# A change to a kernel

A Trainium2 kernel in Tile for eight cores. Each change is traced through the code before it is run; then its result is given, and at the end why.

## The inputs

From the reference program:

~~~python
D_MODEL = 1024
BATCH = 1
SEQ = 512
DEPTH = 1
N_BRANCH = 4
BRANCH_WIDTH = 512
EPS = 1e-6
Q_BLOCK = 128
GM_GROUPS = 4
GM_CHUNK = 128
GM_GROUP_DIM = BRANCH_WIDTH // GM_GROUPS
DSA_HEADS = 4
DSA_HEAD_DIM = BRANCH_WIDTH // DSA_HEADS
DSA_LATENT = 128
IDX_HEADS = 4
IDX_DIM = 64
TOPK_MAX = 256
CONV_WIDTH = 3
FOX_HEADS = 4
FOX_HEAD_DIM = BRANCH_WIDTH // FOX_HEADS
W = BRANCH_WIDTH
IN_SPLITS = (
    W, W, W,
    W, DSA_LATENT, IDX_HEADS * IDX_DIM, IDX_DIM, IDX_HEADS, W,
    W, W, W, W,
    W, W, W, FOX_HEADS, W,
    N_BRANCH * D_MODEL,
)
IN_WIDTH = sum(IN_SPLITS)
kernel_name = "hybrid_parallel_gated_mixers"
_drawn_inputs = setup_float32
def setup_float32(seed: int = 0) -> dict:
    key = jax.random.key(0)
    ks = jax.random.split(key, 16)
    f32 = jnp.float32
    nrm = lambda k, shp, sc: jax.random.normal(k, shp, f32) * sc
    return {
        'x': nrm(ks[0], (BATCH, SEQ, D_MODEL), 1.0),
        'norm_g': 1.0 + nrm(ks[1], (DEPTH, D_MODEL), 0.05),
        'w_in': nrm(ks[2], (DEPTH, D_MODEL, IN_WIDTH), D_MODEL ** -0.5),
        'gm_ln_g': 1.0 + nrm(ks[3], (DEPTH, W), 0.05),
        'gm_ln_b': nrm(ks[4], (DEPTH, W), 0.02),
        'gm_w_s': nrm(ks[5], (DEPTH, GM_GROUPS, GM_CHUNK, GM_CHUNK), GM_CHUNK ** -0.5),
        'gm_b_s': 1.0 + nrm(ks[6], (DEPTH, GM_GROUPS, GM_CHUNK), 0.1),
        'dsa_kv_g': 1.0 + nrm(ks[7], (DEPTH, DSA_LATENT), 0.05),
        'dsa_w_uk': nrm(ks[8], (DEPTH, DSA_HEADS, DSA_LATENT, DSA_HEAD_DIM), DSA_LATENT ** -0.5),
        'dsa_w_uv': nrm(ks[9], (DEPTH, DSA_HEADS, DSA_LATENT, DSA_HEAD_DIM), DSA_LATENT ** -0.5),
        'conv_w': nrm(ks[10], (DEPTH, CONV_WIDTH, W), CONV_WIDTH ** -0.5),
        'fox_b_f': jax.random.uniform(ks[11], (DEPTH, FOX_HEADS), f32, minval=1.0, maxval=4.0),
        'w_branch': nrm(ks[12], (DEPTH, N_BRANCH, W, D_MODEL), W ** -0.5),
        'w_out': nrm(ks[13], (DEPTH, D_MODEL, D_MODEL), 0.5 * D_MODEL ** -0.5),
        'final_g': 1.0 + nrm(ks[14], (D_MODEL,), 0.05),
    }
def setup_float32(seed=0):
    import zlib
    import numpy as np
    out = dict(_drawn_inputs(seed))
    spreads = {}
    factors = {'gm_ln_g': 8.0, 'gm_ln_b': 51.332, 'gm_b_s': 3.536, 'dsa_kv_g': 8.0, 'fox_b_f': 29.088}
    for name, (base, spread) in spreads.items():
        noise = np.random.default_rng([zlib.crc32(name.encode()), seed]).standard_normal(out[name].shape)
        drawn = base * np.exp(spread * noise) if base else spread * noise
        out[name] = __import__('jax').numpy.asarray(drawn.astype(out[name].dtype))
    for name, factor in factors.items():
        out[name] = (out[name] * factor).astype(out[name].dtype)
    return out
def setup_inputs():
    return {k: jnp.asarray(v).astype(jnp.bfloat16) for k, v in setup_float32(0).items()}
~~~

## The kernel

This version passes the check below. Parts that the changes do not touch are left out, as marked.

~~~python
from concourse import mybir
import concourse.bass as bass
import numpy as np
from concourse.libnrt import PhysicalAddress, get_dma_mask_from_physical, physical_to_logical_core_id
BF = mybir.dt.bfloat16
F32 = mybir.dt.float32
F32R = mybir.dt.float32r
I16 = mybir.dt.int16
AF = mybir.ActivationFunctionType
ALU = mybir.AluOpType
GROUPS = [list(range(8))]
BIG = 2.0 ** 100
# ... lines 13 to 24 left out
def _chip_cores(arm, node):
    cores = range(arm % 128 // 8 * 8, arm % 128 // 8 * 8 + 8)
    return {physical_to_logical_core_id(k, node) % 8: k for k in cores}
def _positions():
    i = np.arange(128)
    pos = np.zeros((8, 128, 3), np.float32)
    for r in range(8):
        pos[r, :, 0] = 64 * r + i % 64
        for qt in range(2):
            pos[r, :, 1 + qt] = 256 * qt + 64 * (i // 32) + 32 * (r // 4) + i % 32
    return pos
def kernel(tc, ins, outs):
# ... lines 37 to 41 left out
    E = mybir.EngineType
    with tc.sbuf_pool(name="sb", bufs=1) as pool, tc.psum_pool(name="ps", bufs=1) as pp, tc.manual_schedule(
        engines={E.PE, E.Activation, E.DVE, E.Pool, E.SP}
    ):
        def T(name, shape, dt=BF, tag=None, bufs=1):
            if tag is None:
                return pool.tile(shape, dt, name=name)
            return pool.tile(shape, dt, name=name, tag=tag, bufs=bufs)
# ... lines 50 to 53 left out
        def pj(name, shape=(128, 512), dt=F32):
            return P(name, shape, dt, "pj", 3)
# ... lines 56 to 81 left out
        for a in range(2):
            v.tensor_tensor(out=i2t[:, a, :], in0=ident[:, 0:64], in1=ident[:, 64:128], op=ALU.add)
# ... lines 84 to 88 left out
        pid = nc.sync.partition_id()
        h_i = pid % 4
        p_i = pid // 4
        vpid = nc.vector.partition_id()
        vp = vpid // 4
        pos = T("pos", [128, 3], F32)
        load(pos[:], pos_d[bass.ds(pid, 1), :, :].rearrange("a p c -> (a p) c"))
        def wtile(name, n):
            return T(name, [128, 8, n])
        def wload(w, expr, n):
            load(w[:], win[:, :, bass.ds(expr, n)])
        w_dk = T("w_dk", [128, 8, 128], BF, "wka", 1)
        wload(w_dk, 5572 + h_i * 128, 128)
# ... lines 102 to 115 left out
        lsx = T("lsx", [128, 8], F32)
        g.memset(lsx[:], 0.0)
# ... lines 118 to 121 left out
        trit = T("trit", [128, 128], F32)
        tri = trit[:]
        g.memset(tri, 1.0)
        g.affine_select(out=tri, in_=tri, pattern=[[1, 128]], compare_op=ALU.is_ge, fill=0.0, base=0, channel_multiplier=-1)
        kidx = T("kidx", [128, 512], F32)
        g.iota(kidx[:], pattern=[[1, 512]], base=0, channel_multiplier=0, allow_small_or_imprecise_dtypes=True)
        hall = [T("hall%d" % i, [128, 4, 8, 64]) for i in range(2)]
        tall = T("tall", [128, 2, 512])
        zq_r = T("zq_r", [128, 8, 2, 64])
        c_r = T("c_r", [128, 8, 2, 66])
        g_r = T("g_r", [128, 8, 4, 64])
        st_r = T("st_r", [128, 8, 2, 6], F32)
        ya_r = T("ya_r", [128, 8, 64])
        yas = T("yas", [128, 8, 64])
# ... lines 136 to 143 stand in the diff
                cc.wait_inc(cc.sems[i], 16, acquire=[tile[:]])
            warm_p = br("warm_p")
            for i in range(6):
# ... lines 147 to 152 stand in the diff
            ms_p = sm("ms_p", (128, 1))
            t.matmul(ms_p[:], lhsT=i2, rhs=ssq[:], start=True, stop=True)
            ms = T("ms", [128, 1], F32)
            v.tensor_scalar(out=ms[:], in0=ms_p[:], scalar1=1.0 / 1024, scalar2=1e-6, op0=ALU.mult, op1=ALU.add)
            rstd = T("rstd", [128, 1], F32)
            g.tensor_tensor(out=rstd[:], in0=ms[:], in1=mhalf[:, 0:1], op=ALU.pow)
            ng_p = at("ng_p", (128, 8), BF)
            t.transpose(ng_p[:], ng8[:], identb[0:8, 0:8])
            norm_g = T("norm_g", [128, 8])
            v.tensor_copy(out=norm_g[:], in_=ng_p[:])
            xr_p = pj("xr_p", (128, 4, 2, 64), BF)
            for j in range(4):
                t.transpose(xr_p[:, j].rearrange("p a b -> p (a b)"), x_hr[:, 128 * j:128 * j + 128], identb[:])
            xs = T("xs", [128, 512])
            v.tensor_scalar(out=xs[:], in0=x_hr[:], scalar1=rstd[:], scalar2=None, op0=ALU.mult)
            xg = F2("xg", (128, 8, 64))
            v.tensor_tensor(
                out=xg[:].rearrange("p (a j) f -> p a j f", a=2), in0=xr_p[:].rearrange("p j a f -> p a j f"),
                in1=norm_g[:].rearrange("p (a j) -> p a j", a=2).unsqueeze(3).to_broadcast([128, 2, 4, 64]), op=ALU.mult)
            hi = T("hi", [128, 8, 64])
            lo = T("lo", [128, 8, 64])
            s.copy(out=hi[:], in_=xg[:])
            for i in range(2):
                t.matmul(warm_p[:], lhsT=warm[:, 0:128], rhs=warm[:], start=True, stop=True)
            xt_p = pj("xt_p", (128, 4, 2, 64), BF)
            for j in range(4):
                t.transpose(xt_p[:, j].rearrange("p a b -> p (a b)"), xs[:, 128 * j:128 * j + 128], identb[:])
            for i in range(2):
                t.matmul(warm_p[:], lhsT=warm[:, 0:128], rhs=warm[:], start=True, stop=True)
            hown = [T("hown%d" % i, [128, 4, 64]) for i in range(2)]
            for hf in range(2):
                v.tensor_tensor(
                    out=hown[hf][:], in0=xt_p[:, :, hf, :],
                    in1=norm_g[:, 4 * hf:4 * hf + 4].unsqueeze(2).to_broadcast([128, 4, 64]), op=ALU.mult)
                cc.remote_dma_broadcast_einops(
                    hall[hf][:].rearrange("p k r f -> p (k r f)"), hown[hf][:].rearrange("p k f -> p (k f)"),
                    remote_sem=cc.sems[hf], repeat="R p (j f) -> S p (j R f)", sizes=dict(f=64))
            for hf in range(2):
                recv(hf, hall[hf])
# ... lines 192 to 197 stand in the diff
            def mm_sp(x, o, c0, n, start, stop):
                for k in range(8):
                    t.matmul(o, lhsT=x[:, k, :], rhs=w_sp[k // 4][:, k % 4, c0:c0 + n], start=start and k == 0, stop=stop and k == 7)
            mm_sp(hi, c_ps[:], 0, 128, True, True)
            mm_sp(hi, ki_p[:], 384, 68, True, False)
            mm_sp(hi, q_p[:], 128, 256, True, False)
            mm_sp(lo, ki_p[:], 384, 68, False, True)
            mm_sp(lo, q_p[:], 128, 256, False, True)
            cj = T("cj", [64, 128])
            cs = T("cs", [64, 1], F32)
            s.activation(out=cj[:], in_=c_ps[:], func=AF.Square, scale=rstd[0:64, :], accum_out=cs[:])
            cms = T("cms", [64, 1], F32)
            g.tensor_scalar(out=cms[:], in0=cs[:], scalar1=1.0 / 128, scalar2=1e-6, op0=ALU.mult, op1=ALU.add)
            crs = T("crs", [64, 1], F32)
# ... lines 212 to 214 left out
            def q4(ap):
                return ap.rearrange("p (h f) -> p h f", h=4).unsqueeze(2).to_broadcast([64, 4, 2, 64])
# ... lines 217 to 225 left out
            v.tensor_copy(out=tin[:, 128:192], in_=kif[:])
            v.scalar_tensor_tensor(out=wab[:], in0=wsb[:], scalar=-1.0, in1=wsb[:], op0=ALU.mult, op1=ALU.max)
            v.tensor_tensor(out=tin[:, 192:256], in0=kif[:], in1=tin[:, 128:192], op=ALU.subtract)
            qw = T("qw", [64, 256], F32)
            v.tensor_tensor(
                out=qw[:].rearrange("p (h f) -> p h f", h=4), in0=q_p[:].rearrange("p (h f) -> p h f", h=4),
                in1=wab[:].unsqueeze(2).to_broadcast([64, 4, 64]), op=ALU.mult)
            tt_p = sm("tt_p", (128, 10, 64), BF)
            for j in (0, 1):
                t.transpose(tt_p[:, j, :], tin[:, 128 * j:128 * j + 128], identb[0:64, 0:64])
            tsend = T("tsend", [128, 2, 64])
            v.tensor_copy(out=tsend[:], in_=tt_p[:, 0:2, :])
            cc.remote_dma_broadcast_einops(
                tall[:].rearrange("p x s -> p (x s)"), tsend[:].rearrange("p x f -> p (x f)"),
# ... lines 240 to 261 stand in the diff
            wload(w_av, 512 + h_i * 128, 128)
            w_dq = wtile("w_dq", 128)
            wload(w_dq, 5060 + h_i * 128, 128)
            bff = T("bff", [128, 1])
            load(bff[:], ins["fox_b_f"][0].partition_broadcast(128))
            w_g = [T("w_g%d" % i, [128, 8, 256]) for i in range(2)]
            gws = T("gws", [128, 128])
            load(gws[:], ins["gm_w_s"][0, 0])
            gbs = T("gbs", [1, 128])
            load(gbs[:], ins["gm_b_s"][0])
            lng = T("lng", [128, 128])
            load(lng[:], ins["gm_ln_g"][0].partition_broadcast(128))
            lnb = T("lnb", [128, 128])
            load(lnb[:], ins["gm_ln_b"][0].partition_broadcast(128))
            w_c = wtile("w_c", 256)
            wload(w_g[0], 7112 + pid * 512, 256)
            wload(w_g[1], 7368 + pid * 512, 256)
            w_zq = wtile("w_zq", 256)
            wload(w_zq, 1024 + pid * 256 + p_i * 452 + ((pid // 2) % 2) * p_i * 3588, 256)
            wload(w_c, 3012 + pid * 256, 256)
            w_au = T("w_au", [128, 8, 128], BF, "wka", 1)
            wload(w_au, h_i * 128, 128)
            v.tensor_tensor(out=q5(tin[:, 768:1280]), in0=q4(qw[:]), in1=q5(tin[:, 256:768]), op=ALU.subtract)
            for j in range(2, 6):
                t.transpose(tt_p[:, j, :], tin[:, 128 * j:128 * j + 128], identb[0:64, 0:64])
            mm_kd(0)
            for j in range(6, 10):
                t.transpose(tt_p[:, j, :], tin[:, 128 * j:128 * j + 128], identb[0:64, 0:64])
            mm_kd(4)
            qiT = T("qiT", [128, 8, 64])
            v.tensor_copy(out=qiT[:], in_=tt_p[:, 2:10, :])
            wsel = T("wsel", [128, 2], F32)
            for i in range(2):
                v.tensor_scalar(out=wsel[64 * i:64 * i + 64, :], in0=wsb[:, 2 * i:2 * i + 2], scalar1=0.0, scalar2=2.0, op0=ALU.is_ge, op1=ALU.mult)
# ... lines 296 to 305 stand in the diff
                    for j in range(2):
                        t.matmul(dots[i][64 * j:64 * j + 64, :], lhsT=qiT[:, 4 * l + 2 * j + i, :], rhs=tall[:, 1, :], start=l == 0, stop=l == 1)
            sw = T("sw", [128, 2, 2, 512])
# ... lines 309 to 327 stand in the diff
            v.tensor_reduce(out=mx[:], in_=s0[:], axis=mybir.AxisListType.X, op=ALU.max, apply_absolute_value=True)
            v.tensor_scalar(out=mx[:], in0=mx[:], scalar1=1e-30, scalar2=1.0 / 32000, op0=ALU.max, op1=ALU.mult)
            inv = T("inv", [128, 1], F32)
            v.reciprocal(out=inv[:], in_=mx[:])
# ... lines 332 to 341 stand in the diff
            def op(eng, name, deps=()):
                def reg(fn):
                    queues[eng].append((name, tuple(deps), fn))
                    return fn
                return reg
            def flush():
                while any(queues.values()):
                    moved = False
                    for e in queues:
                        while queues[e] and all(d in done for d in queues[e][0][1]):
                            nm, _, fn = queues[e].pop(0)
                            fn()
                            done.add(nm)
                            moved = True
                    assert moved, {e: q[0][:2] for e, q in queues.items() if q}
            zf = zq_r[:].rearrange("p r b f -> p (r b) f")
            cf = c_r[:].rearrange("p r b f -> p (r b) f")
            gf = g_r[:].rearrange("p r b f -> p (r b f)").rearrange("p (n j f) -> p n j f", n=4, j=8)
            vas = F2("vas", (128, 2, 128))
# ... lines 361 to 363 left out
            ls, pre = lsx[:, 0:4], lsx[:, 4:8]
# ... lines 365 to 410 left out
            def _():
                p = R["va"] = pj("va_p", (128, 2, 128))
                for c in range(2):
                    mm8(p[:, c, :], lambda k: rows_a(k, 128 * c, 128), lambda k: w_av[:, k, :])
            def pe_proj(name, w, off):
                @op("PE", name)
                def _():
                    p = R[name] = pj(name + "_p")
                    mm8(p[:], lambda k: w[:, k, off:off + 128], H)
            def pe_half(name, w, rows):
                @op("PE", name)
                def _():
                    p = R[name] = pj(name + "_p", (128, 256))
# ... lines 424 to 426 left out
            pe_half("qd", w_dq, rows_d)
            pe_half("ua", w_au, lambda k: rows_a(k, 0, 256))
            @op("PE", "cum", ["lsx"])
# ... lines 430 to 434 left out
            @op("PE", "ck", ["cumb"])
            def _():
                p = R["ck"] = sm("ck_p")
                for kb in range(4):
                    t.matmul(p[:, 128 * kb:128 * kb + 128], lhsT=R["cumb"][:, kb, :], rhs=ident, start=True, stop=True)
            pe_proj("g1", w_g[0], 128)
            @op("PE", "ws", ["ld1"])
            def _():
                p = R["ws"] = br("wsT_p", (128, 140), BF)
                t.transpose(p[:, 0:128], gws[:], identb[:])
                t.transpose(p[:, 128:140], cw12[:], identb[0:12, 0:12])
            pe_proj("c0", w_c, 0)
            @op("PE", "lgd", ["qdT"])
            def _():
                R["lgd"] = []
# ... lines 450 to 456 stand in the diff
                p = R["uk"] = pj("ukT_p", (128, 4, 128), BF)
                for i in range(4):
                    t.transpose(p[:, i, :], w_uk[:, i, :], identb[:])
            @op("PE", "cn")
            def _():
                p = R["cn"] = pj("cn_p", (128, 4, 128), BF)
                for i in range(4):
                    t.transpose(p[:, i, :], tall[:, 0, 128 * i:128 * i + 128], identb[:])
            @op("PE", "ql", ["ukT", "zq_send"])
            def _():
                p = R["ql"] = pj("ql_p", (128, 4, 64))
                for i in range(4):
                    t.matmul(p[:, i, :], lhsT=R["ukT"][:, i].rearrange("d q j -> d (q j)"), rhs=zf[:, 4 + i, :], start=True, stop=True)
            @op("PE", "lgb", ["qlT"])
            def _():
                R["lgb"] = []
                for j in range(2):
                    lg = at("lgb%d" % j)
                    t.matmul(lg[:], lhsT=R["qlT"][:, 128 * j:128 * j + 128], rhs=tall[:, 0, :], start=True, stop=True)
                    R["lgb"].append(lg)
            def pe_split(name, w, off):
                for i in range(2):
                    @op("PE", name + "a" * (1 - i))
                    def _(i=i):
                        if i == 0:
                            R[name] = pj(name + "_p")
                        for k in range(4 * i, 4 * i + 4):
                            t.matmul(R[name][:], lhsT=w[:, k, off:off + 128], rhs=H(k), start=k == 0, stop=k == 7)
            pe_split("c1", w_c, 128)
            pe_split("g2", w_g[1], 0)
            pe_split("g3", w_g[1], 128)
            def pe_pt(nm, nk):
                @op("PE", nm + "_pt", [nm + "_e", nm + "_dg"])
                def _():
                    p = R[nm + "_pt"] = pj(nm + "_pt", (128, nk // 128, 128))
                    for kb in range(nk // 128):
                        t.matmul(p[:, kb, :], lhsT=R[nm + "_e"][:, 128 * kb:128 * kb + 128], rhs=R[nm + "_dg"][:], start=True, stop=True)
            def pe_yd(qt):
                @op("PE", "yd%d" % qt, ["d%d_ptb" % qt])
                def _():
# ... lines 497 to 503 stand in the diff
                    p = R["ol%d" % j] = at("ol_p%d" % j, (128, 128))
                    for kb in range(4):
                        t.matmul(p[:], lhsT=R["cnat"][:, kb, :], rhs=R["b%d_ptb" % j][:, kb, :], start=kb == 0, stop=kb == 3)
            @op("PE", "conv", ["cy", "diag"])
            def _():
                p = R["conv"] = sm("conv_p", (128, 4, 64))
                for b in range(4):
                    for j in range(3):
                        t.matmul(p[:, b, :], lhsT=diag[:, j, b, :], rhs=R["cy"][:, b, j:j + 64], start=j == 0, stop=j == 2)
            def pe_branch(n, y):
                @op("PE", "br%d" % n, [y, "wb%d" % n])
                def _():
                    p = R["br%d" % n] = (at if n == 0 else br)("b_p%d" % n, (128, 8, 64))
                    for j in range(8):
# ... lines 518 to 525 left out
            @op("PE", "mix", ["vn", "wsTp"])
            def _():
                p = R["mix"] = br("mix_p", (128, 2, 128))
                t.matmul(p[:], lhsT=ones_r[:], rhs=gbs[:].unsqueeze(1).to_broadcast([1, 2, 128]), start=True, stop=False)
# ... lines 530 to 533 left out
            @op("PE", "o", ["ol", "ld2"])
            def _():
                p = R["o"] = at("o_p", (128, 4, 64))
                for i in range(4):
                    t.matmul(p[:, i, :], lhsT=w_uv[:, i, :], rhs=R["ol"][:, 64 * i:64 * i + 64], start=True, stop=True)
            done.update(())
            pe_branch(2, "yc")
            pe_branch(0, "ya")
            pe_branch(3, "yd")
            @op("PE", "br1", ["yb"])
            def _():
                R["br1"] = [(at, br)[i]("b_p1%d" % i, (128, 4, 64)) for i in range(2)]
                for j in range(8):
                    for w in range(4):
                        t.matmul(R["br1"][j // 4][:, j % 4, :], lhsT=wb[1][:, w, 128 * j:128 * j + 128], rhs=R["yb"][:, w, :], start=w == 0, stop=w == 3)
            def act_copy(name, dep, mk, src=None):
                @op("ACT", name, [dep])
                def _():
                    d = R[name] = mk()
                    s.copy(out=d[:], in_=(src or (lambda: R[dep][:]))())
            @op("ACT", "vas", ["va"])
            def _():
                s.copy(out=vas[:], in_=R["va"][:])
            @op("ACT", "fl", ["fa"])
            def _():
                fe = T("fe", [128, 4], F32)
                s.activation(out=fe[:], in_=R["fa"][:], func=AF.Exp)
                R["fl"] = T("fl", [128, 4], F32)
                s.activation(out=R["fl"][:], in_=fe[:], func=AF.Ln, bias=1.0)
            def act_z(b):
                @op("ACT", "zst%d" % b, ["z%d" % b])
                def _():
                    s.copy(out=zst[:, :, b, :], in_=R["z%d" % b][:].rearrange("p (r f) -> p r f", r=8))
# ... lines 567 to 570 left out
            def act_c(b):
                @op("ACT", "cst%d" % b, ["c%d" % b])
                def _():
                    cv = R["c%d" % b][:].rearrange("p (r f) -> p r f", r=8)
                    s.copy(out=cst[:, :, b, 2:66], in_=cv)
                    s.copy(out=cst[:, 1:8, b, 0:2], in_=cv[:, 0:7, 62:64])
            @op("ACT", "tab")
# ... lines 578 to 581 left out
            act_copy("qdT", "qd", lambda: T("qdT", [128, 256]))
            act_copy("uaT", "ua", lambda: T("uaT", [128, 256]))
            act_copy("cumb", "cum", lambda: F2("cumb", (128, 4, 128)), lambda: R["cum"][:].unsqueeze(2).to_broadcast([128, 4, 128]))
            act_g(0)
            @op("ACT", "cks", ["ck"])
            def _():
                R["cks"] = F2("cks")
                s.mul(R["cks"][:], R["ck"][:], -1.0 / SCALE)
            act_g(1)
            @op("ACT", "vn0", ["nmr"])
            def _():
                R["vn0"] = F2("vn0", (128, 2, 128))
                for c in range(2):
                    s.activation(out=R["vn0"][:, c, :], in_=vas[:, c, :], func=AF.Identity, scale=R["ar"][:, c:c + 1], bias=R["nmr"][:, c:c + 1])
            act_c(0)
            @op("ACT", "zt", ["zq_send"])
            def _():
                z = R["zt"] = T("zt", [128, 16, 64])
# ... lines 600 to 602 left out
            act_copy("ukT", "uk", lambda: T("ukT", [128, 4, 32, 4]), lambda: R["uk"][:].rearrange("d j (h q) -> d h q j", h=4))
            act_copy("cnat", "cn", lambda: T("cnat", [128, 4, 128]))
            def act_exp(nm, nk):
                @op("ACT", nm + "_e", [nm + "_lo"])
                def _():
                    e = R[nm + "_e"] = T(nm + "_e", [128, nk], BF, "ex", 3)
# ... lines 609 to 613 left out
            act_copy("qlT", "ql", lambda: T("qlT", [128, 256]), lambda: R["ql"][:].rearrange("p h f -> p (h f)"))
            @op("ACT", "ct", ["c_send"])
            def _():
                R["ct"] = T("ct", [128, 4, 64])
                s.activation(out=R["ct"][:], in_=cf[:, 12:16, 2:66], func=AF.Tanh, scale=0.5)
            def act_pt(nm, nk):
                act_copy(nm + "_ptb", nm + "_pt", lambda: T(nm + "_ptb", [128, nk // 128, 128]))
            def act_yd(qt):
                @op("ACT", "ydT%d" % qt, ["yd%d" % qt])
                def _():
                    if qt == 0:
                        R["ydT"] = T("ydT", [128, 256])
                    s.copy(out=R["ydT"][:, 128 * qt:128 * qt + 128], in_=R["yd%d" % qt][:])
# ... lines 627 to 634 left out
            @op("ACT", "ol", ["ol1"])
            def _():
                R["ol"] = T("ol", [128, 256])
                for j in range(2):
                    s.copy(out=R["ol"][:, 128 * j:128 * j + 128], in_=R["ol%d" % j][:])
            qj = T("qj", [128, 512], BF, tag="junk", bufs=1)
            cand = [T("cand%d" % n, [128, 1], F32) for n in range(NB)]
            sj = T("sj", [128, 18], F32)
            cur = [cand0]
            def topk(n):
                @op("DVE", "topk%d" % n)
                def _():
                    e = min(n + 3, 17)
                    v.tensor_scalar(out=qj[:], in0=qs[:], scalar1=cur[0][:], scalar2=None, op0=ALU.is_ge, op1=ALU.add, accum_out=cnts[:, 1 + n:2 + n])
                    v.scalar_tensor_tensor(out=sj[:, 0:e], in0=cnts[:, 0:e], scalar=128.0, in1=steps[:, 0:e], op0=ALU.is_ge, op1=ALU.mult, accum_out=cand[n][:])
                    cur[0] = cand[n]
            topk(0)
            topk(1)
            @op("DVE", "fa")
# ... lines 654 to 660 stand in the diff
            @op("DVE", "stats", ["vas"])
            def _():
                for c in range(2):
                    v.bn_stats(out=st[:, c, :], in_=vas[:, c, :])
            topk(3)
            topk(4)
            @op("DVE", "lsx", ["fl"])
            def _():
                v.scalar_tensor_tensor(out=ls, in0=ff[:], scalar=0.0, in1=R["fl"][:], op0=ALU.min, op1=ALU.subtract)
                v.tensor_tensor_scan(out=pre[:, 1:4], data0=ls[:, 0:3], data1=ls[:, 0:3], initial=0.0, op0=ALU.add, op1=ALU.bypass)
            topk(5)
            topk(6)
            topk(7)
            @op("DVE", "av", ["st_send"])
            def _():
                st4 = T("st4", [128, 2, 4, 6], F32)
                v.tensor_copy(out=st4[:].rearrange("p c r x -> p r c x"), in_=st_r[:, bass.ds(vp * 4, 4), :, :])
# ... lines 678 to 680 left out
                R["av"] = T("av", [128, 2], F32)
                v.tensor_scalar(out=R["av"][:], in0=mv[:, :, 1], scalar1=1e-6, scalar2=None, op0=ALU.add)
# ... lines 683 to 685 left out
            @op("DVE", "nmr", ["ar"])
            def _():
                R["nmr"] = T("nmr", [128, 2], F32)
                v.scalar_tensor_tensor(out=R["nmr"][:], in0=R["mv"][:, :, 0], scalar=-1.0, in1=R["ar"][:], op0=ALU.mult, op1=ALU.mult)
# ... lines 690 to 693 left out
            @op("DVE", "wsTp", ["ws"])
# ... lines 695 to 702 left out
            bb = T("bb", [128, 512])
            @op("DVE", "sel1")
            def _():
                thr = cur[0]
                v.tensor_scalar(out=eq[:], in0=qs[:], scalar1=thr[:], scalar2=-BIG, op0=ALU.is_equal, op1=ALU.mult)
                v.tensor_scalar(out=qj[:], in0=qs[:], scalar1=thr[:], scalar2=None, op0=ALU.is_gt, op1=ALU.add, accum_out=n1[:, 0:1])
                R["cumq"] = F2("cumq")
                v.tensor_tensor_scan(out=R["cumq"][:], data0=eq[:], data1=eq[:], initial=0.0, op0=ALU.add, op1=ALU.bypass)
                v.tensor_scalar(out=n1[:, 1:2], in0=n1[:, 0:1], scalar1=-128.0, scalar2=BIG, op0=ALU.add, op1=ALU.mult)
                v.tensor_scalar(out=lt[:], in0=qs[:], scalar1=thr[:], scalar2=-BIG, op0=ALU.is_lt, op1=ALU.mult)
# ... lines 713 to 715 left out
            def dve_lo(nm, lgk, idx, nk, bias):
                def fn():
                    lo_ = R[nm + "_lo"] = T(nm + "_lo", [128, nk], F32, "f2k", 8)
                    m = R[nm + "_m"] = T(nm + "_m", [128, 2], F32)
                    v.tensor_tensor_reduce(out=lo_[:], in0=R[lgk][idx][:], in1=bias(), scale=1.0, scalar=-3.0e38, op0=ALU.add, op1=ALU.max, accum_out=m[:, 0:1])
                    v.tensor_scalar(out=m[:, 1:2], in0=m[:, 0:1], scalar1=-SCALE, scalar2=None, op0=ALU.mult)
                return fn
            for qt in range(2):
                op("DVE", "d%d_lo" % qt, ["lgd", "bd"])(dve_lo("d%d" % qt, "lgd", qt, 256 * (qt + 1), lambda qt=qt: R["bd"][qt][:, 0:256 * (qt + 1)]))
            @op("DVE", "bb")
            def _():
                v.tensor_tensor(out=bb[:], in0=lt[:], in1=R["e2"][:], op=ALU.add)
            zs = T("zs", [128, 16, 64])
            @op("DVE", "zs", ["zt"])
            def _():
                zt = R["zt"]
                v.scalar_tensor_tensor(out=zs[:, 0:4, :], in0=zt[:, 0:4, :], scalar=1.0, in1=zf[:, 0:4, :], op0=ALU.add, op1=ALU.mult)
                v.scalar_tensor_tensor(out=zs[:, 8:16, :], in0=zt[:, 8:16, :], scalar=1.0, in1=zf[:, 8:16, :], op0=ALU.add, op1=ALU.mult)
            for j in range(2):
                op("DVE", "b%d_lo" % j, ["lgb"])(dve_lo("b%d" % j, "lgb", j, 512, lambda: bb[:]))
            def dve_dg(nm):
                @op("DVE", nm + "_dg", [nm + "_e"])
# ... lines 738 to 743 left out
            @op("DVE", "d0_ptb", ["d0_pt"])
            def _():
                R["d0_ptb"] = T("d0_ptb", [128, 2, 128])
                v.tensor_copy(out=R["d0_ptb"][:], in_=R["d0_pt"][:])
# ... lines 748 to 750 left out
            @op("DVE", "cy", ["c_send"])
            def _():
                R["cy"] = T("cy", [128, 4, 66])
                v.tensor_tensor(out=R["cy"][:], in0=cf[:, 4:8, :], in1=cf[:, 8:12, :], op=ALU.mult)
                R["czs"] = T("czs", [128, 4, 64])
                v.tensor_tensor(out=R["czs"][:], in0=cf[:, 12:16, 2:66], in1=cf[:, 0:4, 2:66], op=ALU.mult)
            @op("DVE", "yc", ["ct", "conv"])
            def _():
                czs = R["czs"]
                v.scalar_tensor_tensor(out=czs[:], in0=R["ct"][:], scalar=1.0, in1=czs[:], op0=ALU.add, op1=ALU.mult)
                R["yc"] = T("yc", [128, 4, 64])
                v.tensor_tensor(out=R["yc"][:], in0=czs[:], in1=R["conv"][:], op=ALU.mult)
            @op("DVE", "yaT", ["mix", "uaT"])
            def _():
                v.tensor_tensor(
                    out=yas[:, bass.ds(vp * 4, 4), :], in0=R["mix"][:].rearrange("p c (r f) -> p (c r) f", r=2),
                    in1=R["uaT"][:].rearrange("p (r f) -> p r f", r=4), op=ALU.mult)
            @op("DVE", "yb", ["o"])
            def _():
                R["yb"] = T("yb", [128, 4, 64])
                v.tensor_tensor(out=R["yb"][:], in0=R["o"][:], in1=zs[:, 8:12, :], op=ALU.mult)
            def dve_y(name, yr, z0, dep):
                @op("DVE", name, [dep])
                def _():
                    y = R[name] = T(name, [128, 4, 64])
                    v.tensor_tensor(
                        out=y[:].rearrange("q h (p f) -> q p h f", p=2), in0=yr[:].rearrange("q (p h) f -> q p h f", p=2),
                        in1=zs[:, z0:z0 + 4, :].rearrange("q h (p f) -> q p h f", p=2), op=ALU.mult)
            acc = [None]
            def dve_last():
                @op("DVE", "add1", ["br1", "g0_send", "g1_send"])
                def _():
                    R["mT"] = []
                    for i in range(2):
                        o = T("bl%d" % i, [128, 4, 64])
                        v.scalar_tensor_tensor(out=o[:], in0=gf[:, 1, 4 * i:4 * i + 4], scalar=1.0, in1=R["br1"][i][:], op0=ALU.add, op1=ALU.mult)
                        m = T("mT%d" % i, [128, 4, 64])
                        v.tensor_tensor(out=m[:], in0=acc[0][:, 4 * i:4 * i + 4], in1=o[:], op=ALU.add)
                        R["mT"].append(m)
            def dve_add(n):
                @op("DVE", "add%d" % n, ["br%d" % n, "g0_send", "g1_send"])
                def _():
                    o = T("bo%d" % n, [128, 8, 64])
                    v.scalar_tensor_tensor(out=o[:], in0=gf[:, n], scalar=1.0, in1=R["br%d" % n][:], op0=ALU.add, op1=ALU.mult)
                    if acc[0] is not None:
                        o2 = T("ba%d" % n, [128, 8, 64])
                        v.tensor_tensor(out=o2[:], in0=acc[0][:], in1=o[:], op=ALU.add)
                        o = o2
                    acc[0] = o
            @op("DVE", "ya", ["ya_send"])
            def _():
                R["ya"] = T("ya", [128, 4, 64])
                v.tensor_tensor(out=R["ya"][:], in0=ya_r[:, bass.ds(vp * 4, 4), :], in1=zs[:, 0:4, :], op=ALU.mult)
            dve_y("yd", yd_r, 12, "yd_send")
# ... lines 805 to 808 left out
            def send(name, i, tile, dst, src, dep, gated=None, a2=True):
                @op("POOL", name, dep)
                def _():
                    if a2:
                        a2a(i, dst, src())
                    else:
                        cc.remote_dma_broadcast_einops(dst, src(), remote_sem=cc.sems[i], repeat="R p f -> S p R f")
# ... lines 816 to 820 left out
            send("st_send", 6, st_r, st_r[:].rearrange("p r c x -> p r (c x)"), lambda: st[:].rearrange("p c x -> p (c x)"), ["stats"], ("gate1", w_uk), a2=False)
            send("zq_send", 3, zq_r, zq_r[:].rearrange("p r b f -> p r (b f)"), lambda: zst[:].rearrange("p s b f -> p (s b f)"), ["zst1"], ("gate3", wb[0][:, 2, 0:1]))
            @op("POOL", "ar", ["av"])
            def _():
                R["ar"] = T("ar", [128, 2], F32)
                g.tensor_tensor(out=R["ar"][:], in0=R["av"][:], in1=mhalf[:, 0:2], op=ALU.pow)
            @op("POOL", "bd", ["cks"])
            def _():
                R["bd"] = []
                for qt in range(2):
                    b_ = F2("bd%d" % qt)
                    nk = 256 * (qt + 1)
                    g.tensor_tensor(out=b_[:, 0:nk], in0=R["cks"][:, 0:nk], in1=cmd[qt][:, 0:nk], op=ALU.add)
                    R["bd"].append(b_)
            @op("POOL", "vn", ["vn0"])
            def _():
                R["vn"] = T("vn", [128, 2, 128])
                g.tensor_tensor(out=R["vn0"][:], in0=R["vn0"][:], in1=lng[:].unsqueeze(1).to_broadcast([128, 2, 128]), op=ALU.mult)
                g.tensor_tensor(out=R["vn"][:], in0=R["vn0"][:], in1=lnb[:].unsqueeze(1).to_broadcast([128, 2, 128]), op=ALU.add)
            send("c_send", 4, c_r, c_r[:].rearrange("p r b f -> p r (b f)"), lambda: cst[:].rearrange("p s b f -> p (s b f)"), ["cst1"], ("gate5", w_o[0]))
            for i in range(2):
                send("g%d_send" % i, (5, 11)[i], g_r, g_r[:, :, 2 * i:2 * i + 2, :].rearrange("p r b f -> p r (b f)"), lambda i=i: gst[i][:].rearrange("p s b f -> p (s b f)"), ["gst%d" % (2 * i + 1)], None if i else ("gate4", wb[1][:, 2, 0:1]))
            send("yd_send", 8, yd_r, yd_r[:], lambda: R["ydT"][:], ["ydT1"])
            send("ya_send", 7, ya_r, ya_r[:], lambda: yas[:].rearrange("p s f -> p (s f)"), ["yaT"], ("gate7", w_o[2]))
            diag = T("diag", [128, 3, 4, 128])
            @op("POOL", "diag", ["wsTp"])
            def _():
                g.tensor_tensor(
                    out=diag[:], in0=identb[:].unsqueeze(1).unsqueeze(1).to_broadcast([128, 3, 4, 128]),
                    in1=cw[:].unsqueeze(3).to_broadcast([128, 3, 4, 128]), op=ALU.mult)
            @op("POOL", "gate2", ["topk8"])
            def _():
                g.tensor_copy(out=wb[0][0:1, 0, 0:1], in_=cand[8][0:1, :])
# ... lines 854 to 861 stand in the diff
                by = {q[0]: q for q in queues[e]}
                assert sorted(by) == sorted(names.split()), set(by) ^ set(names.split())
                queues[e] = [by[n] for n in names.split()]
            flush()
            mT = R["mT"]
            cut = [slice(0, 384), slice(384, 512)]
            s.activation(out=warma[:], in_=warm[:, 0:1], func=AF.Sqrt)
            f_o = [sm("f_o0", (128, 384)), br("f_o1", (128, 128))]
            for c in range(2):
                for k in range(8):
                    for hf in range(2):
                        t.matmul(f_o[c][64 * hf:64 * hf + 64, :], lhsT=mT[k // 4][:, k % 4, :], rhs=w_o[k // 2][:, k % 2, 512 * hf + cut[c].start:512 * hf + cut[c].stop], start=k == 0, stop=k == 7)
            rs = T("rs", [128, 2], F32)
            width = [384, 128]
            rr = [F2("rr%d" % i, (128, width[i])) for i in range(2)]
            for i in range(2):
                v.scalar_tensor_tensor(out=rr[i][:], in0=f_o[i][:], scalar=0.25, in1=x_hr[:, cut[i]], op0=ALU.mult, op1=ALU.add)
                rj = T("rj%d" % i, [128, width[i]], BF, "ex", 3)
                if i == 0:
                    s.activation(out=rj[:], in_=rr[i][:], func=AF.Square, accum_out=rs[:, i:i + 1])
                else:
                    v.tensor_tensor_reduce(out=rj[:], in0=rr[i][:], in1=rr[i][:], scale=1.0, scalar=0.0, op0=ALU.mult, op1=ALU.add, accum_out=rs[:, i:i + 1])
# ... lines 884 to 898 left out
            for arm in tc.SwitchCoreId([E.Pool, E.SP], n=128):
                rank = arm.logical % 8
                chip = _chip_cores(int(arm), arm.node_id_4)
                if rank:
                    to = PhysicalAddress.from_phys(chip[0], node_id=arm.node_id_4)
                    for hf in range(2):
                        cc.remote_dma(
                            fin_r[64 * hf:64 * hf + 64, rank - 1, :], fin[64 * hf:64 * hf + 64, :], remote_sem=cc.sems[9 + hf], pid=to.pnc, routing_id=to.rid,
                            dma_engine_mask=get_dma_mask_from_physical(chip[rank], chip[0]))
                else:
                    total = sum(bin(get_dma_mask_from_physical(chip[r], chip[0])).count("1") for r in range(1, 8))
                    for hf in range(2):
                        cc.wait_inc(cc.sems[9 + hf], total, acquire=[fin_r[64 * hf:64 * hf + 64]])
                    for hf in range(2):
                        nc.sync.dma_start(
                            out=out[0][64:512, 512 * hf:512 * hf + 512].rearrange("(r f) c -> f r c", r=7),
                            in_=fin_r[64 * hf:64 * hf + 64, :, :])
~~~

## The check

Each version is built for the chip and then run in the instruction-level simulator with its race detector on. The run must end, and the outputs must be finite and agree with the reference within bounds. A version can fail by a data race, a semaphore race, a deadlock, NaN or inf, wrong values, a read of memory that it has not written, or a refusal by the build. The simulator fills memory that was never written with NaN and refuses most reads of bytes that still belong to an earlier tile. Tile gives a tile its slot at its first write; tiles of one tag take their slots in the order in which the code first writes them, while other ready work may be reordered; a deadlock over slots is found when the kernel is built.

## Change 1, to the kernel above

~~~diff
--- before.py
+++ after.py
@@ -136,8 +136,10 @@
         g.memset(yas[:], 0.0)
         yd_r = T("yd_r", [128, 8, 32])
         fin_r = T("fin_r", [128, 7, 512])
-        shared = [hall[0][:], hall[1][:], tall[:], zq_r[:], c_r[:], g_r[:], st_r[:], ya_r[:], yd_r[:], fin_r[:]]
-        with tc.collective(replica_groups=GROUPS, shared_outs=shared, sems=12) as cc:
+        kv = T("kv", [128, 2, 516])
+        kv_f = kv[:, :, 512:516].bitcast(F32)
+        shared = [kv[:], hall[0][:], hall[1][:], tall[:], zq_r[:], c_r[:], g_r[:], st_r[:], ya_r[:], yd_r[:], fin_r[:]]
+        with tc.collective(replica_groups=GROUPS, shared_outs=shared, sems=13) as cc:
             def a2a(i, dst, src):
                 cc.remote_dma_broadcast_einops(dst, src, remote_sem=cc.sems[i], rearrange="R p (S f) -> S p R f")
             def recv(i, tile):
@@ -147,6 +149,8 @@
                 t.matmul(warm_p[:], lhsT=warm[:, 0:128], rhs=warm[:], start=True, stop=True)
             tpid = nc.tensor.partition_id()
             tp = tpid // 4
+            apid = nc.scalar.partition_id()
+            ap = apid // 4
             sqj = T("sqj", [128, 512], BF, tag="junk", bufs=1)
             ssq = T("ssq", [128, 1], F32)
             s.activation(out=sqj[:], in_=x_hr[:], func=AF.Square, accum_out=ssq[:])
@@ -192,6 +196,10 @@
             v.tensor_tensor(out=lo[:], in0=xg[:], in1=hi[:], op=ALU.subtract)
             def H(k):
                 return hall[k // 4][:, k % 4].rearrange("p r f -> p (r f)")
+            def rows_d(k):
+                return H(k).rearrange("p (r a f) -> p r a f", r=8, a=2)[:, :, bass.ds(tp, 1), :].rearrange("p r a f -> p r (a f)")
+            def rows_a(k, c, n):
+                return H(k)[:, bass.ds(tp * 256 + c, n)]
             c_ps = br("c_ps", (64, 128))
             q_p = at("q_p", (64, 256))
             ki_p = at("ki_p", (64, 68))
@@ -240,22 +248,16 @@
                 remote_sem=cc.sems[2], repeat="R p (j f) -> S p (j R f)", sizes=dict(f=64))
             recv(2, tall)
             s.copy(out=q5(tin[:, 256:768]), in_=q4(qw[:]))
-            kd_p = pj("kd_p")
+            kd_p = pj("kd_p", (128, 256))
             def mm_kd(k0):
                 for k in range(k0, k0 + 4):
-                    t.matmul(kd_p[:], lhsT=w_dk[:, k, :], rhs=H(k), start=k == 0, stop=k == 7)
-            kdT = T("kdT", [128, 512])
+                    t.matmul(kd_p[:], lhsT=w_dk[:, k, :], rhs=rows_a(k, 0, 256), start=k == 0, stop=k == 7)
             w_dv = T("w_dv", [128, 8, 129])
             gate(w_dv[:])
             c01 = T("c01", [128, 512])
             cneg = T("cneg", [128, 512])
             g.tensor_scalar(out=c01[:], in0=kidx[:], scalar1=pos[:, 0:1], scalar2=None, op0=ALU.is_le)
             g.tensor_scalar(out=cneg[:], in0=kidx[:], scalar1=pos[:, 0:1], scalar2=-32768.0, op0=ALU.is_gt, op1=ALU.mult)
-            cmd = []
-            for qt in range(2):
-                m = T("cmd%d" % qt, [128, 512])
-                g.tensor_scalar(out=m[:], in0=kidx[:], scalar1=pos[:, 1 + qt:2 + qt], scalar2=-BIG, op0=ALU.is_gt, op1=ALU.mult)
-                cmd.append(m)
             load(w_dv[:, :, 0:128], win[:, :, bass.ds(6084 + h_i * 128, 128)])
             load(w_dv[:, :, 128:129], win[:, :, bass.ds(6596 + h_i, 1)])
             w_av = wtile("w_av", 128)
@@ -296,10 +298,6 @@
             wd = [T("wd%d" % i, [128, 128]) for i in range(2)]
             for i in range(2):
                 v.scalar_tensor_tensor(out=wd[i][:], in0=i2, scalar=wsel[:, i:i + 1], in1=i2, op0=ALU.mult, op1=ALU.subtract)
-            def rows_d(k):
-                return H(k).rearrange("p (r a f) -> p r a f", r=8, a=2)[:, :, bass.ds(tp, 1), :].rearrange("p r a f -> p r (a f)")
-            def rows_a(k, c, n):
-                return H(k)[:, bass.ds(tp * 256 + c, n)]
             dots = [at("dots0"), at("dots1")]
             for i in range(2):
                 for l in range(2):
@@ -309,19 +307,32 @@
             for i in range(2):
                 s.activation(out=sw[:, 0, i, :], in_=dots[i][:], func=AF.Relu)
                 v.scalar_tensor_tensor(out=sw[:, 1, i, :], in0=dots[i][:], scalar=0.0, in1=sw[:, 0, i, :], op0=ALU.max, op1=ALU.subtract)
-            s.copy(out=kdT[:], in_=kd_p[:])
-            vd_p = [pj("vd_p%d" % i, (128, 2, 129)) for i in range(2)]
-            def mm_vd(kb):
+            s.copy(out=kv[:, bass.ds(ap, 1), 0:256], in_=kd_p[:].unsqueeze(1))
+            vd_p = pj("vd_p", (128, 2, 129))
+            for c in range(2):
                 for k in range(8):
-                    t.matmul(vd_p[kb // 2][:, kb % 2, :], lhsT=H(k)[:, 128 * kb:128 * kb + 128], rhs=w_dv[:, k, :], start=k == 0, stop=k == 7)
-            mm_vd(0)
+                    t.matmul(vd_p[:, c, :], lhsT=rows_a(k, 128 * c, 128), rhs=w_dv[:, k, :], start=k == 0, stop=k == 7)
             sc_p = sm("sc_p")
             for l in range(2):
                 for i in range(2):
                     t.matmul(sc_p[:], lhsT=wd[i][:], rhs=sw[:, l, i, :], start=l + i == 0, stop=l + i == 2)
-            mm_vd(1)
-            mm_vd(2)
-            mm_vd(3)
+            s.copy(out=kv[:, bass.ds(ap, 1), 256:512].rearrange("p a (c f) -> p (a c) f", c=2), in_=vd_p[:, :, 0:128])
+            s.copy(out=kv_f[:, bass.ds(ap, 1), :], in_=vd_p[:, :, 128].unsqueeze(1))
+            pairs = [(a, b) for c in range(0, 128, 8) for a in range(c, c + 8) for b in range(c, c + 8) if abs(physical_to_logical_core_id(a, 0) - physical_to_logical_core_id(b, 0)) == 4]
+            (kv_inc,) = {bin(get_dma_mask_from_physical(a, b)).count("1") for a, b in pairs}
+            for arm in tc.SwitchCoreId([E.Pool], n=128):
+                rank = arm.logical % 8
+                chip = _chip_cores(int(arm), arm.node_id_4)
+                to = PhysicalAddress.from_phys(chip[rank ^ 4], node_id=arm.node_id_4)
+                cc.remote_dma(
+                    kv[:, rank // 4, :], kv[:, rank // 4, :], remote_sem=cc.sems[12], pid=to.pnc, routing_id=to.rid,
+                    dma_engine_mask=get_dma_mask_from_physical(chip[rank], chip[rank ^ 4]))
+            cc.wait_inc(cc.sems[12], kv_inc, acquire=[kv[:]])
+            cmd = []
+            for qt in range(2):
+                m = T("cmd%d" % qt, [128, 512])
+                g.tensor_scalar(out=m[:], in0=kidx[:], scalar1=pos[:, 1 + qt:2 + qt], scalar2=-BIG, op0=ALU.is_gt, op1=ALU.mult)
+                cmd.append(m)
             s0 = F2("s0")
             v.tensor_tensor(out=s0[:], in0=sc_p[:], in1=c01[:], op=ALU.mult)
             mx = T("mx", [128, 1], F32)
@@ -332,10 +343,6 @@
             qs = T("qs", [128, 512], I16)
             v.scalar_tensor_tensor(out=qs[:], in0=s0[:], scalar=inv[:], in1=cneg[:], op0=ALU.mult, op1=ALU.add)
             ff = T("ff", [128, 4], F32)
-            vd = T("vd", [128, 4, 128])
-            for i in range(2):
-                s.copy(out=ff[:, 2 * i:2 * i + 2], in_=vd_p[i][:, :, 128])
-                s.copy(out=vd[:, 2 * i:2 * i + 2, :], in_=vd_p[i][:, :, 0:128])
             R = {}
             queues = {e: [] for e in ("PE", "ACT", "DVE", "POOL", "SP")}
             done = set()
@@ -450,7 +457,7 @@
                 for qt in range(2):
                     nk = 256 * (qt + 1)
                     lg = (at, br)[qt]("lgd%d" % qt, (128, nk))
-                    t.matmul(lg[:], lhsT=R["qdT"][:, 128 * qt:128 * qt + 128], rhs=kdT[:, 0:nk], start=True, stop=True)
+                    t.matmul(lg[:], lhsT=R["qdT"][:, 128 * qt:128 * qt + 128], rhs=kv[:, 0:qt + 1, 0:256], start=True, stop=True)
                     R["lgd"].append(lg)
             @op("PE", "uk", ["ld1"])
             def _():
@@ -497,7 +504,7 @@
                     p = R["yd%d" % qt] = br("yd_p%d" % qt, (128, 128))
                     nb = 2 * (qt + 1)
                     for kb in range(nb):
-                        t.matmul(p[:], lhsT=vd[:, kb, :], rhs=R["d%d_ptb" % qt][:, kb, :], start=kb == 0, stop=kb == nb - 1)
+                        t.matmul(p[:], lhsT=kv[:, kb // 2, 256 + 128 * (kb % 2):384 + 128 * (kb % 2)], rhs=R["d%d_ptb" % qt][:, kb, :], start=kb == 0, stop=kb == nb - 1)
             def pe_ol(j):
                 @op("PE", "ol%d" % j, ["b%d_ptb" % j])
                 def _():
@@ -654,7 +661,7 @@
             def _():
                 bffs = T("bffs", [128, 1], F32)
                 v.tensor_copy(out=bffs[:], in_=bff[:])
-                v.tensor_scalar(out=ff[:], in0=ff[:], scalar1=bffs[:], scalar2=None, op0=ALU.add)
+                v.tensor_scalar(out=ff[:].rearrange("p (a c) -> p a c", a=2), in0=kv_f, scalar1=bffs[:], scalar2=None, op0=ALU.add)
                 R["fa"] = T("fa", [128, 4], F32)
                 v.scalar_tensor_tensor(out=R["fa"][:], in0=ff[:], scalar=-1.0, in1=ff[:], op0=ALU.mult, op1=ALU.min)
             topk(2)
@@ -854,8 +861,8 @@
             done.update(["wb%d" % n for n in range(4)])
             order = {
                 "PE": "va qd g0 cum lgd cn ck z0 uk z1 g1 d0_pt d1_pt ws c0 ql c1a lgb c1 yd0 yd1 g2a g2 g3a b0_pt g3 b1_pt mix conv ua ol0 ol1 br3 o br2 br0 br1",
-                "ACT": "fl vas qdT tab cumb cnat gst0 cks zst0 d0_e ukT zst1 d1_e gst1 d1_ptb vn0 cst0 qlT cst1 ydT0 ydT1 zt b0_e b1_e gst2 b0_ptb ct gst3 b1_ptb uaT ol",
-                "DVE": "fa topk0 topk1 topk2 lsx stats topk3 topk4 topk5 topk6 topk7 topk8 d0_lo topk9 d1_lo av d0_dg topk10 d1_dg topk11 nmr topk12 wsTp topk13 d0_ptb topk14 topk15 sel1 bb b0_lo b1_lo b0_dg zs b1_dg yd cy yc yaT add3 yb ya add2 add0 add1",
+                "ACT": "vas qdT fl tab cumb cnat gst0 cks zst0 d0_e ukT zst1 d1_e gst1 d1_ptb vn0 cst0 qlT cst1 ydT0 ydT1 zt b0_e b1_e gst2 b0_ptb ct gst3 b1_ptb uaT ol",
+                "DVE": "topk0 topk1 fa topk2 stats topk3 lsx topk4 topk5 topk6 topk7 topk8 d0_lo topk9 d1_lo av d0_dg topk10 d1_dg topk11 nmr topk12 wsTp topk13 d0_ptb topk14 topk15 sel1 bb b0_lo b1_lo b0_dg zs b1_dg yd cy yc yaT add3 yb ya add2 add0 add1",
                 "POOL": "st_send gate1 bd zq_send gate3 gate2 ar g0_send gate4 diag c_send gate5 yd_send vn g1_send ya_send gate7",
             }
             for e, names in order.items():
~~~

### Trace

1. The hunks, in order.
   - H1 adds `kv` (128 x 2 x 516 bf16) and its F32 view `kv_f`, puts `kv` in `shared`, and sets `sems=13`.
   - H2 adds `apid` and `ap` on the scalar engine.
   - H3 and H5 move `rows_d` and `rows_a` up.
   - H4 narrows `kd_p` to (128, 256), drops `kdT`, and moves `cmd` away.
   - H6 rewrites the k/v projection. One `vd_p` replaces two, three ACT copies go into `kv`, a Pool switch holds a `remote_dma`, and a wait on `cc.sems[12]` follows.
   - H7 drops `vd` and the `ff` copies.
   - H8, H9 and H10 make `lgd`, `yd` and `fa` read `kv`.
   - H11 reorders the ACT and DVE lists.

2. H1 sizes. A slot is 516 bf16, or 1032 bytes, and two slots take 2064 bytes. `kdT` (1024) and `vd` (1024) leave, so growth is 16 bytes before padding. The view covers elements 512 to 515, starting at byte 1024 of a slot. The slot step of 1032 bytes is a multiple of 4, so the F32 view is [128, 2, 2] with aligned starts. That meets the Trainium skill's SBUF rule that an operand starts at a multiple of its element size.

3. H2 and H3 values. `h_i = pid % 4` and `ap = tp = pid // 4`. Core 1 has head 1 and half 0, core 5 has head 1 and half 1, and core 7 has head 3 and half 1. `H(k)` is `p (r f)`, so its column is the sequence position. `H(k)[:, bass.ds(tp * 256 + c, n)]` on core 5 with c=0 and n=256 takes positions 256 to 511. `tp` is set before the new place of `rows_a`, so the move leaves no name undefined.

4. H4. `mm_kd(0)` runs k=0..3 with start at k=0, and `mm_kd(4)` runs k=4..7 with stop at k=7. Output is 256 columns, and rhs `rows_a(k, 0, 256)` is 256 columns. The transposes between go to `tt_p`, another PSUM tile, so the group's written-bits survive. This closes.

5. H6 projection. For c=0 then c=1, eight matmuls each go to `vd_p[:, c, :]`, 129 columns. The whole tile is 258 F32, 1032 bytes, inside one 2 KiB bank. Does the start of c=1 destroy c=0? By the Trainium skill's PSUM page, a first matmul clears bits over the bank and not data. Group c=0 has already had its k=7 matmul, so nothing is added later and its data stays.

6. H6 copies. `kd_p[:].unsqueeze(1)` is [128, 1, 256], equal to `kv[:, bass.ds(ap, 1), 0:256]`. The value destination is [128, 1, 256] split to [128, 2, 128], equal to `vd_p[:, :, 0:128]`. The forget columns `vd_p[:, :, 128].unsqueeze(1)` are [128, 1, 2], as is the `kv_f` slot. ScalarE may read PSUM and write SBUF. Merging a size-1 `a` with `c` has a counterpart in `rows_d`, which merges `a` of 1 with `f`. All 516 elements of the own slot are written: 0-255, 256-511, and two F32 over 512-515. No byte that is sent is unwritten.

7. Who fills the other slot? Core 1 sends `kv[:, 0, :]` to rank 5's slot 0, and core 5 sends slot 1 to rank 1's slot 1. Core 0 pairs with 4, and core 7 with 3. The locally written slot is never the one the peer writes, so local ACT writes and the incoming write are disjoint. An arrival before the local copies is also harmless, since `kv` is in `shared_outs` and has its own storage.

8. Is the send ordered after the ACT copies? The source is the same tile, accessed through `kv` and `kv_f`. Tile tracks the accesses, and a dynamic index can only widen the range. The switch names only Pool, and its arms hold only a remote DMA. The last block's arms add SP, and it also uses `nc.sync.dma_start`.

9. Semaphore 12. The indices used elsewhere are 0 to 11, so 12 is new and in range of 13. One peer increments it, and one wait takes `kv_inc`. The amount is the popcount of the mask, the same accounting as the final block's `total`. The pairs loop keeps ordered pairs of one chip whose logical ids differ by 4. The one-element unpack refuses to build if the counts differ, so a version that builds has one count for the pairs it enumerated under node 0. The mask function is not printed. No second increment can meet this wait.

10. Could the two waits lock? Each Pool queue sends before it waits. The send needs ACT copies, which need PE results from `hall` and `w_dv`. The `hall` waits and `gate(w_dv[:])` precede the switch. Moved behind the wait is only `cmd`, whose reader `bd` comes later on Pool. `c01` and `cneg`, read by DVE next, remain ahead. There is no cycle.

11. Readers. `cc.wait_inc(..., acquire=[kv[:]])` claims all of `kv`, so `lgd`, `yd` and `fa` follow the arrival. For `lgd` qt=0, `kv[:, 0:1, 0:256]` is 256 keys; for qt=1, two slots are 512 keys, matching `nk`. The rhs is three-dimensional against a flat output, and `rows_d` is likewise three-dimensional beside the flat 256-column `qd` tile, though that body is left out. For `yd`, kb=0 gives slot 0 columns 256:384, kb=1 384:512, kb=2 slot 1 256:384, and kb=3 slot 1 384:512. These are the key blocks in order. `fa` flattens (a, c) to kb = 2a + c, and `ff` is now first written there.

12. Does the send read the F32 words as bf16, and could that matter? The low half of an F32 may form a bf16 NaN pattern. Both ends have the same dtype, so bytes pass unchanged, and the only reader uses `kv_f`. Whether the simulator inspects DMA payloads is not stated, so a small doubt remains.

13. H11 lists. First pass: PE emits `va`, `qd`, `g0` and stops at `cum`. ACT emits `vas`, `qdT` and stops at `fl`. DVE emits `topk0 topk1 fa topk2 stats topk3` and stops at `lsx`. Then ACT emits `fl`, DVE emits `lsx`, and PE resumes. With three `pj` slots, `kd`, `vd`, `va`, `qd`, `g0` follow one another, and `vd_p` is read by ACT before the queues start, so `g0` finds a slot.

14. Precision is unchanged: keys and values are rounded to bf16 as before, and forget logits stay F32. The riskiest new access is the peer's write to the other slot of `kv`, closed by `cc.wait_inc(cc.sems[12], kv_inc, acquire=[kv[:]])`. The residual doubts are the unpack of `kv_inc` and the payload view of step 12. The forecast is that the version passes.

Verdict before the run: it passes the check (chance of passing: 75 in 100).

### Result

The version produced NaN or inf.

~~~text
concourse.bass_interp.WorkerFailure: Worker process crashed during simulation: 1 (exit code 1), 2 (exit code 1), 4 (exit code 1), 8 (exit code 1)
Worker 1 raised bass_rust.NonfiniteError: kv_183 has 1 nan elements, 0.0015140503875968993%
(The other workers' errors are in this exception's `raised`, and on stderr.)
~~~

## Trying a fix

Step 12 names the fault. The message's 0.00151% is 1 in 66048, and 128 x 516 is 66048: the `remote_dma` operand, one slot of `kv` read as bf16, where one half of an F32 forget word forms a NaN pattern. The send needs an integer view.

~~~diff
--- before.py
+++ after.py
@@ -326,5 +326,5 @@
                 to = PhysicalAddress.from_phys(chip[rank ^ 4], node_id=arm.node_id_4)
                 cc.remote_dma(
-                    kv[:, rank // 4, :], kv[:, rank // 4, :], remote_sem=cc.sems[12], pid=to.pnc, routing_id=to.rid,
+                    kv[:, rank // 4, :].bitcast(I16), kv[:, rank // 4, :].bitcast(I16), remote_sem=cc.sems[12], pid=to.pnc, routing_id=to.rid,
                     dma_engine_mask=get_dma_mask_from_physical(chip[rank], chip[rank ^ 4]))
             cc.wait_inc(cc.sems[12], kv_inc, acquire=[kv[:]])
~~~

An I16 element has no NaN pattern, both operands have the same element size and dtype, and the same 1032 bytes per partition move. Storage, semaphore counts and readers stay as they were. The new risk is that the remote send refuses a bitcast view of a shared tile; the printed kernel bitcasts only compute operands. A fault in values behind the crash is less likely, since steps 3 to 11 match shapes and key order. Chance of passing: 82 in 100.

The patched version passed the check.

The run confirms that the I16 view of both operands passes; the patched version was not run on a chip. The same bytes move in the same order under the same count, so the patch only quiets the check. It keeps the whole change but gives up the NaN check on this payload, keys and values included. Sending columns 0 to 511 as bf16 and `kv_f` in a second copy would keep it, with a doubled count.

## Why change 1 failed

The deciding rule is the check's stated failure for NaN or inf, applied to an operand's elements in the dtype of its view. Before the change the forget logits went from F32 PSUM into the F32 tile `ff` and never passed through a bf16 view. On a chip the bytes would arrive intact, since source and destination dtypes match and no cast takes place, and only the checker objects.

The trace in hindsight. Step 12 found the place and left it: "Whether the simulator inspects DMA payloads is not stated, so a small doubt remains." The check's own terms name NaN or inf as a failure, and the trace never estimated how often the pattern occurs. A slot holds 128 x 2 = 256 F32 words. If the low bits are close to uniform, each low half is NaN or inf with a chance of about 1/256, so about one bad element per core is expected and over eight cores one was nearly certain. Calling the doubt small had no count behind it, and step 14 carried it into a pass.

Step 10 is also wrong: "Each Pool queue sends before it waits" and "Moved behind the wait" treat `cc.wait_inc` as a Pool instruction. By default it only declares a count and holds no engine; the later readers of `kv`, such as `lgd`, `yd` and `fa`, wait for it. The conclusion that no cycle forms stands.

Step 2 was right on bytes and alignment, but legality of the view does not cover how another access types the same bytes.

To carry over. When a change lets an access read bytes under another float dtype than the one they were written in, a DMA that only moves them included, check that access against a checker that rejects NaN or inf, and count the elements that could form such a pattern. An integer view of both operands moves the same bytes without that test.
